# A change to a kernel

A Trainium2 kernel in raw Bass. Each change is traced through the code before it is run; then its result is given, and at the end why.

## The inputs

From the reference program:

~~~python
D_MODEL = 1024
BATCH = 1
SEQ = 256
DEPTH = 1
N_MEM = 256
D_MIX = D_MODEL
DN_HEADS = 4
DN_HEAD_DIM = 128
DN_WIDTH = DN_HEADS * DN_HEAD_DIM
CONV_WIDTH = 4
CHUNK = 64
S5_WIDTH = D_MIX - DN_WIDTH
S5_CH_PER_GROUP = 16
S5_GROUPS = S5_WIDTH // S5_CH_PER_GROUP
S5_STATE = 64
X_HEADS = 4
X_HEAD_DIM = D_MODEL // X_HEADS
D_FF = -(-8 * D_MODEL // (3 * 256)) * 256
EPS = 1e-6
OFF_Q = 0
OFF_K = OFF_Q + DN_WIDTH
OFF_V = OFF_K + DN_WIDTH
OFF_Z = OFF_V + DN_WIDTH
OFF_A = OFF_Z + DN_WIDTH
OFF_B = OFF_A + DN_HEADS
OFF_U = OFF_B + DN_HEADS
D_IN = OFF_U + S5_WIDTH
DEPTH_2 = 2
HEAD_DIM = 64
N_HEADS = D_MODEL // HEAD_DIM
N_SB_HEADS = N_HEADS // 2
N_MOBA_HEADS = N_HEADS - N_SB_HEADS
N_FOX_HEADS = N_HEADS
Q_BLOCK = 128
MOBA_BLOCK = 256
MOBA_TOPK = 3
ROPE_THETA = 10000.0
MEM_LEN = 256
XA_HEADS = 4
XA_HEAD_DIM = 64
XA_DIM = XA_HEADS * XA_HEAD_DIM
D_FF_2 = 2816
CONV_WIDTH_2 = 3
RMS_EPS = 1e-6
NEG_INF = -1e9
N_EVEN = (DEPTH_2 + 1) // 2
N_ODD = DEPTH_2 // 2
def setup_inputs(seed=0):
    out = dict(first_inputs(seed))
    for name, value in second_inputs(seed + 1).items():
        if name != "x":
            out[name + "_2"] = value
    return out
def setup_inputs(seed=0):
    import zlib
    import numpy as np
    out = dict(_drawn_inputs(seed))
    spreads = {}
    factors = {'norm_mix_g': 3.097,
     'dn_norm_g': 4.849,
     's5_a_re': 8.0,
     's5_a_im': 3.014,
     's5_b_re': 4.348,
     's5_b_im': 4.272,
     's5_c_re': 4.276,
     's5_c_im': 4.274,
     's5_log_dt': 3.15,
     's5_b_glu': 8.0,
     'norm_x_g': 8.0,
     'norm_mem_g': 8.0,
     'norm_ffn_g': 3.123,
     'norm_mix_g_2': 3.486,
     'norm_xa_g_2': 8.0,
     'norm_mem_g_2': 8.0,
     'norm_ffn_g_2': 2.951,
     'ffn_conv_b_2': 2.914,
     'final_norm_g_2': 2.791}
    for name, (base, spread) in spreads.items():
        noise = np.random.default_rng([zlib.crc32(name.encode()), seed]).standard_normal(out[name].shape)
        drawn = base * np.exp(spread * noise) if base else spread * noise
        out[name] = __import__('jax').numpy.asarray(drawn.astype(out[name].dtype))
    for name, factor in factors.items():
        out[name] = (out[name] * factor).astype(out[name].dtype)
    return out
~~~

## The kernel

This version passes the check below. Parts that the changes do not touch are left out, as marked.

~~~python
from contextlib import ExitStack
import numpy as np
import concourse.bass as bass
from concourse import mybir
P = 128
T = 256
D = 1024
KD = D // P
TT = T // P
F32, F32R, BF16, I32 = mybir.dt.float32, mybir.dt.float32r, mybir.dt.bfloat16, mybir.dt.int32
ACT = mybir.ActivationFunctionType
ALU = mybir.AluOpType
# ... lines 13 to 21 left out
LINEARS = [
    ("w_in", "fm", 8, 21), ("m_k1", "fm", 8, 2), ("m_v1", "tok", 8, 2), ("m_k0", "fm", 8, 2), ("m_v0", "tok", 8, 2),
    ("x_v", "tok", 8, 8), ("x_k", "fm", 8, 8), ("glu", "fm", 4, 4), ("w_out", "fm", 8, 8), ("x_q", "fm", 8, 8), ("x_o", "fm", 8, 8), ("ffn0", "ffn", 8, NF),
    ("ab_q", "fm", 8, 8), ("ab_k", "fm", 8, 8), ("ab_v", "tok", 8, 8), ("ab_o", "fm", 8, 8),
    ("m_q0", "fm", 8, 2), ("m_o0", "fm", 2, 8), ("ffn1", "ffn", 8, NF),
    ("fox_q", "fm", 8, 8), ("fox_k", "fm", 8, 8), ("fox_f", "fm", 8, 1), ("fox_v", "tok", 8, 8), ("fox_o", "fm", 8, 8),
    ("m_q1", "fm", 8, 2), ("m_o1", "fm", 2, 8), ("ffn2", "ffn", 8, NF),
# ... lines 29 to 33 left out
SLOTS = _n
SHAPE = {name: (k, m) for name, _, k, m in LINEARS}
KIND = {name: kind for name, kind, _, _ in LINEARS}
STEPS = [(name, j) for name in ("w_in", "m_k1", "m_v1", "m_k0", "m_v0", "x_v", "x_k")
         for j in range(SHAPE[name][0] * SHAPE[name][1] // 8)]
# ... lines 39 to 49 stand in the diff
MEM2A_AT = {21 + m // 4: range(4 * (m // 4), 4 * (m // 4) + 4) for m in (0, 4)}
MEM1_AT = {25 + i: range(2 * i, 2 * i + 2) for i in range(4)}
MEM_SUMS_AT = {6 + m: m for m in range(KD)}
PAR, _n = {}, 0
for _name, _w in [("g_mix", 8), ("g_x", 8), ("g_mem", 8), ("g_ffn", 8), ("g_fin", 8), ("g2_mix0", 8), ("g2_mix1", 8),
# ... lines 55 to 107 left out
    def inc(self, label, *events, by=1):
        sem = self.sem(label)
        self.counts[label] += by
        for e in events:
            assert e not in self.events, e
            self.events[e] = (label, self.counts[label])
        return sem, by
    def at(self, event):
        if self.known is None:
            return self.sem("first_pass"), 1
        label, value = self.known[event]
        return self.sem(label), value
    def last(self, label):
        return self.sem(label), self.counts[label]
def lo_on_pool(s):
    return s % 2 == 1 if FIRST["w_in"] < s < FIRST["glu"] else s % 3 == 2
def build(nc, io, known):
    with ExitStack() as ctx:
        sig = Signals(nc, ctx, known)
        inc, at, last = sig.inc, sig.at, sig.last
# ... lines 128 to 139 left out
        R, MR1, MR2 = (sb(n, [P, T])[:] for n in ("rstd", "mem_rstd1", "mem_rstd2"))
        RC = sb("rstd_cols", [P, 3, TT])
        SQ = sb("squares", [P, 2, T])
        HG = sb("gained", [P, 2, T])
        SMALL = sb("small", [P, 512])
# ... lines 145 to 147 left out
        bank = [PS[:, i, :] for i in range(8)]
# ... lines 149 to 168 left out
        QKV = area(0, 12, T)
        Z = area(3072, 4, T)
        U = area(4096, 4, T)
        XS = area(5120, 2, T)
        ER, EI = area(5632, 2, T), area(6144, 2, T)
        VR, VI, TR, TI = (area(6656 + 512 * i, 2, T) for i in range(4))
# ... lines 175 to 181 left out
        BRE, BIM = area(16896, 16, 32), area(17408, 16, 32)
        BBT = area(17920, 2, 4, P)
# ... lines 184 to 208 left out
        def _(sp):
# ... lines 210 to 212 left out
            for s in range(SLOTS):
                if s == 2:
                    sp.dma_start(BRE, io["b_re"]).then_inc(*inc("b_re_landed", "b_re", by=16))
                    sp.dma_start(BIM, io["b_im"]).then_inc(*inc("b_im_landed", "b_im", by=16))
                    sp.dma_start(CRE, io["c_re"]).then_inc(*inc("c_re_landed", "c_re", by=16))
                    sp.dma_start(CIM, io["c_im"]).then_inc(*inc("c_im_landed", "c_im", by=16))
                if s == 4:
                    sp.dma_start(MEM1, io["mem1"]).then_inc(*inc("mem1_landed", "mem1", by=16))
                    sp.dma_start(MEM2, io["mem2"]).then_inc(*inc("mem2_landed", "mem2", by=16))
                if s == FIRST["ffn0"] + 8:
                    sp.wait_ge(*at(("h", "f0", 0)))
                    sp.dma_start(LATE, io["late"]).then_inc(*inc("late_landed", "late", by=16))
                    sp.dma_start(POSI, io["pos"].to_broadcast([P, T])).then_inc(*inc("pos_landed", "pos", by=16))
# ... lines 226 to 233 left out
        def _(pe):
# ... lines 235 to 256 left out
            def fm(name, m, x, x_ready):
# ... lines 258 to 271 left out
            def tok_slot(name, j, x, x_ready):
# ... lines 273 to 294 left out
            def mean_square(tag, m, out=None):
                pe.wait_ge(*at(("sq", tag, m)))
                ins = mm(bank[2][:, 0:T] if out is None else out, con("ones_d", P), SQ[:, sq_slot(tag, m), :],
                         start=m == 0 and tag != "mem1", stop=m == KD - 1, skip_group_check=out is not None)
                ins.then_inc(*inc("sums_done", ("sum", tag, m)))
            def rstd_cols(tag, src, b=bank[2]):
                pe.wait_ge(*at(("r", tag)))
                for tt in range(TT):
                    ins = tp(b[:, T + 32 * tt:T + 32 * tt + 32], src[0:32, tt * P:tt * P + P], ident[0:32, 0:32])
                ins.then_inc(*inc("sums_done", ("rc_ps", tag)))
# ... lines 305 to 307 left out
            def s5_turn():
                pe.wait_ge(*at("s5_bb"))
                for c in range(2):
                    for g in range(4):
                        ins = tp(bank[3 + c][:, g * P:(g + 1) * P],
                                 (VR, VI)[c].rearrange("p a b -> p (a b)")[:, g * P:(g + 1) * P], ident)
                ins.then_inc(*inc("s5_pe", "s5_turned"))
            def s5_in(n):
                if n:
                    pe.wait_ge(*at(("s5_v", n - 1)))
                pe.wait_ge(*at("s5_bbt"))
                pe.wait_ge(*at(("u", n // 2)))
                for c in range(2):
                    for j in range(2):
                        q = 32 * ((2 * n + j) % 4)
                        ins = mm(bank[3 + j][:, c * T:(c + 1) * T], BBT[q:q + 32, c, (2 * n + j) // 4, :],
                                 U[q:q + 32, n // 2, :], start=True, stop=True)
                ins.then_inc(*inc("s5_pe", ("s5_bu", n)))
            def s5_out(n):
                if n % 2 == 0 and n:
                    pe.wait_ge(*at(("s5_y", n // 2 - 1)))
                pe.wait_ge(*at(("s5_x", n)))
                pe.wait_ge(*at("s5_cneg"))
                pe.wait_ge(*at("c_re"))
                for j in range(2):
                    t = 2 * n + j
                    q = 32 * (t % 4)
                    out = bank[2][q:q + 32, T:2 * T]
                    mm(out, CRE[:, t, :], XR[:, j, :], start=True, stop=False, tile_position=(0, q))
                    ins = mm(out, CIM[:, t, :], XI[:, j, :], start=False, stop=True, tile_position=(0, q))
                ins.then_inc(*inc("s5_pe", ("s5_c", n)))
# ... lines 339 to 344 left out
            def delta_l2(i):
                if i == 0:
                    pe.wait_ge(*at(("rc", "mem1")))
                pe.wait_ge(*at(("qk_sq", i)))
                b = take(("l2", i))
                for j in range(2):
                    ins = mm(b[:, j * T:(j + 1) * T], con("n_ones", P), XS[:, j, :], start=True, stop=True)
                ins.then_inc(*inc("delta_pe", ("l2", i)))
            def delta_gates():
                pe.wait_ge(*at("g_rows"))
                pe.wait_ge(*at("beta_rows"))
                for i in range(2):
                    b = take(("gb", i))
                    for j in range(2):
                        ins = mm(b[:, j * T:(j + 1) * T], sel(2 * i + j, 0, 4), GATE[0:4, 0, :], start=True, stop=True)
                    ins.then_inc(*inc("delta_pe", ("gb", i)))
                for step_, r in (("g_cols", 0), ("b_cols", 32)):
                    b = take(step_)
                    for c in range(2):
                        ins = mm(b[:, 4 * c:4 * c + 4], GATE[r:r + 4, r // 32, c * P:(c + 1) * P],
                                 ident[r:r + 4, r:r + 4], start=True, stop=True)
                    ins.then_inc(*inc("delta_pe", step_))
            def delta_betas():
                for i in range(2):
                    b = take(("bb", i))
                    for j in range(2):
                        ins = mm(b[:, j * T:(j + 1) * T], sel(2 * i + j, 32, 4), GATE[32:36, 1, :],
                                 start=True, stop=True)
                    ins.then_inc(*inc("delta_pe", ("bb", i)))
            def hc(i, half):
                return 2 * half + i // 2, i % 2
            def delta_kk():
                pe.wait_ge(*at(("qk_n", 3)))
                for half in range(2):
                    for what, q0 in (("kk", 4), ("qk", 0)):
                        b = take((what, half))
                        for i in range(4):
                            h, c = hc(i, half)
                            ins = mm(b[:, i * P:(i + 1) * P], QKV[:, 4 + h, c * P:(c + 1) * P],
                                     QKV[:, q0 + h, c * P:(c + 1) * P], start=True, stop=True)
                        ins.then_inc(*inc("delta_pe", (what, half)))
# ... lines 386 to 410 left out
            def delta_vt():
                for half in range(2):
                    b = take(("vt", half))
                    for i in range(4):
                        h, c = hc(i, half)
                        ins = tp(b[:, i * P:(i + 1) * P], QKV[:, 8 + h, c * P:(c + 1) * P], ident)
                    ins.then_inc(*inc("delta_pe", ("vt", half)))
                b = take("kt")
                for h in range(4):
                    ins = tp(b[:, h * P:(h + 1) * P], QKV[:, 4 + h, 0:P], ident)
                ins.then_inc(*inc("delta_pe", "kt"))
# ... lines 422 to 448 stand in the diff
                    delta_vt()
                if s in LEVEL_AT:
                    delta_y(LEVEL_AT[s])
                if s - 1 in LEVEL_AT:
                    delta_p(LEVEL_AT[s - 1])
            glu = lambda m: fm("glu", m, A, lambda k: ("glu_lo", "glu", k))
# ... lines 455 to 470 left out
            for h in range(4):
                ins = mm(b[:, h * P:(h + 1) * P], QKV[:, 4 + h, P:2 * P], S1[:, h, :], start=True, stop=True)
# ... lines 473 to 496 left out
            def residual(name, x, x_ready, tag):
                for m in range(KD):
                    fm(name, m, x, x_ready)
                    if m:
                        mean_square(tag, m - 1)
                mean_square(tag, KD - 1)
# ... lines 503 to 540 left out
            def values(tag, h, dims, v, causal, ready, probs):
                pe.wait_ge(*at(ready))
# ... lines 543 to 562 left out
            def ffn(name, tag, tag_next):
                s = FIRST[name]
                for f in range(NF + 1):
                    if f < NF:
                        for g in range(2):
# ... lines 568 to 570 left out
                            for k in range(KD):
                                if f == 0 and g == 0:
                                    pe.wait_ge(*at(("a_lo", tag, k)))
# ... lines 574 to 650 left out
        def _(act):
            do = nc.scalar.activation
            done = [0]
            def ahead(s):
                while done[0] <= min(s + SPLIT_SLOTS - 1, SLOTS - 1):
# ... lines 656 to 666 left out
            def square(tag, m, src, ready):
                act.wait_ge(*at(ready))
                if ("sq_used", tag, m) in sq_before:
                    act.wait_ge(*at(sq_before["sq_used", tag, m]))
                do(SQ[:, sq_slot(tag, m), :], src, ACT.Square).then_inc(*inc("squares", ("sq", tag, m)))
            def hi(tag, m, x, src, ready, after=None, key="a_hi"):
                act.wait_ge(*at(ready))
# ... lines 674 to 681 left out
            def step(ins):
                ins.then_inc(*inc("scalar_step"))
                act.wait_ge(*last("scalar_step"))
# ... lines 685 to 704 left out
            def s5_tables(n):
                er_, ei_ = TABLES[n % 2]
                act.wait_ge(*at(("s5_arg", n)))
                if n >= 2:
                    act.wait_ge(*at(("s5_x", n - 2)))
                do(ei_, TR, ACT.Sin, scale=SIN_2PI).then_inc(*inc("s5_act", ("s5_ei", n)))
                do(er_, TR, ACT.Abs).then_inc(*inc("s5_act", ("s5_eabs", n)))
                act.wait_ge(*at(("s5_eabs", n)))
                do(er_, er_, ACT.Sin, scale=-SIN_2PI, bias=half_pi_c).then_inc(*inc("s5_act", ("s5_e", n)))
            def conv_first(c):
                act.wait_ge(*at(("xs", c)))
                do(QKV[:, c, :], XS[:, c % 2, :], ACT.Copy, scale=par("conv_w", 36 + c)).then_inc(
                    *inc("conv_act", ("tap3", c)))
            def conv_silu(c):
                act.wait_ge(*at(("conv", c)))
                do(QKV[:, c, :], QKV[:, c, :], ACT.Silu).then_inc(*inc("conv_act", ("qkv", c)))
# ... lines 721 to 727 left out
            def tok_all(name, dst, tag, i):
                K, M = SHAPE[name]
                per = K * min(M, 4) // 8
                act.wait_ge(*at(("rc", tag)))
                for j in range(K * M // 8):
                    ahead(FIRST[name] + j)
# ... lines 734 to 747 stand in the diff
                do(RN, RN, ACT.Exp, scale=-0.5).then_inc(*inc("delta_act", ("rn", i)))
            def delta_gate_rows():
                act.wait_ge(*at("ab"))
                do(SMALL[0:4, 160:416], GATE[0:4, 0, :], ACT.Abs, bias=par("dt_bias", rows=slice(0, 4))).then_inc(
                    *inc("delta_act"))
                act.wait_ge(*last("delta_act"))
                do(SMALL[0:4, 160:416], SMALL[0:4, 160:416], ACT.Exp, scale=-1.0).then_inc(*inc("delta_act"))
                act.wait_ge(*last("delta_act"))
                do(SMALL[0:4, 160:416], SMALL[0:4, 160:416], ACT.Ln, bias=one_c[0:4, :]).then_inc(
                    *inc("delta_act", "softplus_ln"))
            def delta_exps():
                for half in range(2):
                    act.wait_ge(*at(("dt_arg", half)))
                    do(DT[:, 4 * half:4 * half + 4, :], DT[:, 4 * half:4 * half + 4, :], ACT.Exp).then_inc(
                        *inc("delta_act", ("dt_exp", half)))
                    b = turn[("gb", half)][0].rearrange("p (a b) -> p a b", a=2)
                    do(E1[:, 2 * half:2 * half + 2, :], b[:, :, P:T], ACT.Exp).then_inc(
                        *inc("delta_act", ("free", ("gb", half))))
                act.wait_ge(*at("col_args"))
                do(SMALL[:, 436:444], SMALL[:, 436:444], ACT.Exp).then_inc(*inc("delta_act", "col_exps"))
            def delta_ys(l):
                for half in range(2):
                    b = turn[("y", l, half)][0].rearrange("p (a b) -> p a b", a=4)
                    act.wait_ge(*at(("y", l, half)))
                    do(YB[:, 4 * half:4 * half + 4, :], b, ACT.Copy).then_inc(
                        *inc("delta_act", ("ys", l, half), ("free", ("y", l, half))))
            def delta_rhs():
                for half in range(2):
# ... lines 776 to 782 left out
                    ins.then_inc(*inc("delta_act", ("rhs", half), ("free", ("vt", half))))
                act.wait_ge(*at("kt"))
                for h in range(4):
                    ins = do(KDEC[:, h, :], turn["kt"][0][:, h * P:(h + 1) * P], ACT.Copy,
                             scale=SMALL[:, 436 + h:437 + h])
# ... lines 788 to 797 stand in the diff
                    square("mem1", m, MEM1[:, m, :], "mem1")
# ... lines 799 to 805 stand in the diff
                    silu_set()
                for m in MEM2A_AT.get(s, ()):
# ... lines 808 to 832 stand in the diff
                if s == VT_AT:
                    delta_rhs()
                if s == 38:
                    act.wait_ge(*at(("s5_y", 3)))
                    do(YS, YS, ACT.Gelu_apprx_tanh).then_inc(*inc("delta_act", "gelu"))
# ... lines 838 to 840 left out
            def glu_out(m):
# ... lines 842 to 844 left out
                do(SG[:, m, :], bank[t % 2][:, 0:T], ACT.Sigmoid,
                   bias=par("b_glu", m)).then_inc(*inc("delta_act", ("sg", m), ("acc", t)))
            def delta_on(i):
# ... lines 848 to 850 left out
                do(ORN[:, i % 2, :], turn[("on", i)][0][:, 0:T], ACT.Ln, bias=eps_c).then_inc(
                    *inc("delta_act", ("free", ("on", i))))
                act.wait_ge(*last("delta_act"))
                do(ORN[:, i % 2, :], ORN[:, i % 2, :], ACT.Exp, scale=-0.5).then_inc(*inc("delta_act", ("orn", i)))
            glu_out(0)
            act.wait_ge(*at("s1"))
            do(S1, turn["s1"][0].rearrange("p (a b) -> p a b", a=4), ACT.Copy).then_inc(
                *inc("delta_act", "s1s", ("free", "s1")))
            glu_out(1)
            for c in range(2):
# ... lines 861 to 863 left out
                do(OT[:, :, c * P:(c + 1) * P], turn[("o", c)][0].rearrange("p (a b) -> p a b", a=4),
                   ACT.Copy).then_inc(*inc("delta_act", ("ot", c), ("free", ("o", c))))
# ... lines 866 to 868 left out
            for i in range(4):
                if i >= 2:
                    act.wait_ge(*at(("on", i - 2)))
                do(SQ[:, i % 2, :], OT[:, i, :], ACT.Square).then_inc(*inc("delta_act", ("o_sq", i)))
# ... lines 873 to 931 left out
            def ffn(name, tag, tag_next, conv=None):
                silu_set()
                s = FIRST[name]
                for f in range(NF + 1):
                    if f < NF:
                        for g in range(2):
                            ahead(s)
                            s += 1
                            if conv is not None:
# ... lines 941 to 943 left out
                                do(FC[:, 2 * (f % 2) + g, :], FS[:, 2 * (f % 3) + g, :], ACT.Identity,
                                   scale=par(f"cw{conv}", 88 + g * NF + f), bias=par(f"cb{conv}", g * NF + f)).then_inc(
                                    *inc("ffn_conv_first", ("fc", tag, f, g)))
                        buf = FS[:, 2 * (f % 3), :] if conv is None else FC[:, 2 * (f % 2), :]
                        act.wait_ge(*at(("fs", tag, f, 0) if conv is None else ("fcv", tag, f, 0)))
# ... lines 949 to 1016 left out
            ffn("ffn2", "f2", "fin2", conv=1)
        @block.vector
        def _(dve):
            v = nc.vector
            done = [0]
            def ahead(s):
                while done[0] <= min(s + SPLIT_SLOTS - 1, SLOTS - 1):
                    n = done[0]
                    if not lo_on_pool(n):
                        dve.wait_ge(*at(("w_hi", n)))
                        v.tensor_tensor(WLO[:, n % SPLIT_SLOTS, :], RAW[:, n % RAW_SLOTS, :],
                                        WHI[:, n % SPLIT_SLOTS, :].bitcast(F32), ALU.subtract).then_inc(
                            *inc("w_lo_made", ("w_lo", n)))
                    done[0] += 1
            def step(ins, *events, label="vector_step"):
                ins.then_inc(*inc(label, *events))
                dve.wait_ge(*last(label))
            def gain(tag, m, src, g, ready=None):
                if ready:
                    dve.wait_ge(*at(ready))
# ... lines 1037 to 1040 left out
            def lo(tag, m, x, src, key=("a_hi", "a_lo")):
                dve.wait_ge(*at((key[0], tag, m)))
                v.tensor_tensor(x[1][:, m, :], src, x[0][:, m, :].bitcast(F32), ALU.subtract).then_inc(
                    *inc("input_lo", (key[1], tag, m)))
            def prepare(tag, x, src, g, ready):
                for m in range(KD + 1):
                    if m < KD:
                        gain(tag, m, src[:, m, :], g, ready)
# ... lines 1049 to 1060 left out
            step(v.tensor_scalar(f, th, 1.0 / TWO_PI, ROUND, ALU.mult, ALU.add))
            step(v.tensor_scalar(f, f, ROUND, None, ALU.subtract))
            step(v.tensor_scalar(turns, th, 1.0 / TWO_PI, None, ALU.mult))
            step(v.tensor_tensor(turns, turns, f, ALU.subtract), "s5_turns")
# ... lines 1065 to 1067 left out
            step(v.tensor_scalar(fr, er, 1.0 / 720, 1.0 / 120, ALU.mult, ALU.add))
            for coef in (1.0 / 24, 1.0 / 6, 0.5, 1.0):
                step(v.tensor_tensor(fr, fr, er, ALU.mult))
                step(v.tensor_scalar(fr, fr, coef, None, ALU.add))
            step(v.tensor_tensor(er, fr, er, ALU.mult))
            for _ in range(8):
                step(v.tensor_scalar(fr, er, 2.0, None, ALU.add))
                step(v.tensor_tensor(er, fr, er, ALU.mult))
            dve.wait_ge(*at("s5_trig"))
            nr, ni, cr, ci, den = (SMALL[:, 160 + 16 * i:176 + 16 * i] for i in range(5))
            mag = SMALL[:, 240:256]
            step(v.tensor_scalar(mag, er, 1.0, None, ALU.add), "s5_mag")
            step(v.tensor_tensor(ni, mag, sin_, ALU.mult))
            step(v.tensor_tensor(nr, er, cos_, ALU.mult))
            step(v.tensor_tensor(cr, sinh_, sinh_, ALU.mult))
            step(v.scalar_tensor_tensor(nr, cr, -2.0, nr, ALU.mult, ALU.add))
            step(v.tensor_tensor(den, a_re, a_re, ALU.mult))
            step(v.tensor_tensor(cr, a_im, a_im, ALU.mult))
            step(v.tensor_tensor(den, den, cr, ALU.add))
            step(v.reciprocal(den, den))
            step(v.tensor_tensor(cr, nr, a_re, ALU.mult))
            step(v.tensor_tensor(ci, ni, a_im, ALU.mult))
            step(v.tensor_tensor(cr, cr, ci, ALU.add))
            step(v.tensor_tensor(cr, cr, den, ALU.mult))
            step(v.tensor_tensor(ci, ni, a_re, ALU.mult))
# ... lines 1093 to 1115 stand in the diff
                step(v.tensor_scalar(TI, TR, ROUND, None, ALU.add), label="s5_vec")
                step(v.tensor_scalar(TI, TI, ROUND, None, ALU.subtract), label="s5_vec")
                v.tensor_tensor(TR, TR, TI, ALU.subtract).then_inc(*inc("s5_vec", ("s5_arg", n)))
            def s5_scan(n):
                er_, ei_ = TABLES[n % 2]
                vr_, vi_ = TURNED[n % 2]
                dve.wait_ge(*at(("s5_e", n)))
                dve.wait_ge(*at(("s5_bu", n)))
                br, bi = (PS[:, 3:5, c * T:(c + 1) * T] for c in range(2))
                if n >= 2:
                    dve.wait_ge(*at(("s5_x", n - 2)))
                v.tensor_tensor(vr_, br, er_, ALU.mult)
                v.tensor_tensor(TR, bi, ei_, ALU.mult)
                v.tensor_tensor(vi_, bi, er_, ALU.mult)
                step(v.tensor_tensor(TI, br, ei_, ALU.mult), ("s5_v", n), label="s5_vec")
                v.tensor_tensor(vr_, vr_, TR, ALU.add)
                step(v.tensor_tensor(vi_, vi_, TI, ALU.subtract), label="s5_vec")
                for z in (vr_, vi_):
                    for j in range(2):
                        r = mag[:, 2 * n + j:2 * n + j + 1].to_broadcast([P, T])
                        ins = v.tensor_tensor_scan(z[:, j, :], r, z[:, j, :], 0.0, ALU.mult, ALU.add)
                ins.then_inc(*inc("s5_vec", ("s5_z", n)))
            def s5_y(g):
                dve.wait_ge(*at(("s5_c", 2 * g + 1)))
                v.scalar_tensor_tensor(YS[:, g, :], U[:, g, :], par("s5_d", g), bank[2][:, T:2 * T],
                                       ALU.mult, ALU.add).then_inc(*inc("s5_vec", ("s5_y", g)))
            def conv(c):
                dve.wait_ge(*at(("tap3", c)))
                for j in (1, 2, 3):
                    ins = v.scalar_tensor_tensor(QKV[:, c, j:T], XS[:, c % 2, 0:T - j], par("conv_w", 12 * (3 - j) + c),
                                                 QKV[:, c, j:T], ALU.mult, ALU.add)
                    if j < 3:
                        step(ins, label="conv_vec")
                    else:
                        ins.then_inc(*inc("conv_vec", ("conv", c)))
            dve.wait_ge(*at(("r", "x")))
            def w_in_out(m):
                dve.wait_ge(*at(("w_in", m)))
                t = ACC_OF["w_in"] + m
                if m < 4:
                    dst, ev = U[:, m, :], ("u", m)
                elif m < 16:
# ... lines 1158 to 1171 stand in the diff
                    *inc("rstd_cols", ("rc", tag)))
            def scaled(name, m, dst, r, scale=1.0):
                t = ACC_OF[name] + m
                dve.wait_ge(*at((name, m)))
                v.scalar_tensor_tensor(dst, acc_bank(t), scale, r, ALU.mult, ALU.mult).then_inc(
# ... lines 1177 to 1182 left out
            def delta_norm(i):
                dve.wait_ge(*at(("rn", i)))
                v.scalar_tensor_tensor(QKV[:, 2 * i:2 * i + 2, :], QKV[:, 2 * i:2 * i + 2, :],
                                       P ** -0.5 if i < 2 else 1.0, RN, ALU.mult, ALU.mult).then_inc(
                    *inc("delta_vec", ("qk_n", i)))
            COL = SMALL[:, 420:436]
            def delta_gate_rows():
# ... lines 1190 to 1192 left out
                step(v.tensor_scalar(GATE[0:4, 0, :], GATE[0:4, 0, :], par("dt_bias", rows=slice(0, 4)), 0.0,
                                     ALU.add, ALU.max))
                step(v.tensor_tensor(GATE[0:4, 0, :], GATE[0:4, 0, :], sp_, ALU.add))
                step(v.tensor_scalar(sp_, GATE[0:4, 0, :], SMALL[0:4, 504:505], -1.0, ALU.mult, ALU.mult))
                for c in range(2):
                    s = slice(c * P, (c + 1) * P)
                    ins = v.tensor_tensor_scan(GATE[0:4, 0, s], one_c[0:4, :].to_broadcast([4, P]),
                                               SMALL[0:4, 160 + c * P:160 + (c + 1) * P], 0.0, ALU.mult, ALU.add)
                ins.then_inc(*inc("vector_step", "g_rows"))
            def delta_cols():
# ... lines 1203 to 1207 left out
                for half in range(2):
                    dve.wait_ge(*at(("gb", half)))
                    for i in range(4):
                        h, c = 2 * half + i // 2, i % 2
                        ins = v.tensor_scalar(DT[:, 4 * half + i, :],
                                              turn[("gb", half)][0][:, (h % 2) * T + c * P:(h % 2) * T + (c + 1) * P],
                                              COL[:, 8 * c + h:8 * c + h + 1], 0.0, ALU.subtract, ALU.min)
                    g_last = turn[("gb", half)][0].rearrange("p (a b) -> p a b", a=2)[:, :, P - 1]
                    v.tensor_tensor(SMALL[:, 436 + 2 * half:438 + 2 * half], g_last, COL[:, 2 * half:2 * half + 2],
                                    ALU.subtract).then_inc(*inc("delta_vec", ("dt_arg", half)))
# ... lines 1218 to 1221 left out
            mask4 = con("mask_le", P).unsqueeze(1).to_broadcast([P, 4, P])
            id4 = ident.unsqueeze(1).to_broadcast([P, 4, P])
# ... lines 1224 to 1231 left out
            def delta_kk():
                for half in range(2):
                    hs = slice(4 * half, 4 * half + 4)
                    dve.wait_ge(*at(("kk", half)))
                    step(v.tensor_tensor(LT[:, hs, :], LT[:, hs, :], four(("kk", half)), ALU.mult),
                         ("free", ("kk", half)), label="delta_vec")
                    dve.wait_ge(*at(("qk", half)))
                    step(v.tensor_tensor(AT[:, hs, :], DT[:, hs, :], four(("qk", half)), ALU.mult),
                         ("free", ("qk", half)), label="delta_vec")
            def couple(l, half):
                hs = slice(4 * half, 4 * half + 4)
                lm = con("levels", P, l * P).unsqueeze(1).to_broadcast([P, 4, P])
# ... lines 1244 to 1248 left out
            def delta_first():
                for half in range(2):
                    hs = slice(4 * half, 4 * half + 4)
                    dve.wait_ge(*at(("bk", 0, half)))
                    v.tensor_tensor(XT[:, hs, :], id4, DT[:, hs, :], ALU.subtract).then_inc(
                        *inc("delta_vec", ("xt", 0, half)))
                    dve.wait_ge(*at(("y", 0, half)))
                    v.tensor_tensor(X[:, hs, :], id4, four(("y", 0, half)), ALU.subtract).then_inc(
                        *inc("delta_vec", ("x", 1, half), ("free", ("y", 0, half))))
            def delta_x(l):
                for half in range(2):
                    hs = slice(4 * half, 4 * half + 4)
                    dve.wait_ge(*at(("p1", l, half)))
                    if l < 6:
                        dve.wait_ge(*at(("p2", l, half)))
                        v.tensor_tensor(X[:, hs, :], X[:, hs, :], four(("p2", l, half)), ALU.subtract).then_inc(
                            *inc("delta_vec", ("x", l + 1, half), ("free", ("p2", l, half))))
                    v.tensor_tensor(XT[:, hs, :], XT[:, hs, :], four(("p1", l, half)), ALU.subtract).then_inc(
# ... lines 1267 to 1272 left out
            for s, (name, j) in enumerate(STEPS):
# ... lines 1274 to 1278 left out
                for m in MEM2A_AT.get(s, ()):
                    input_part("mem2a", m, A, MEM2, "g2_mem0")
                    if m == KD - 1:
                        input_part("mem2a", KD, A, MEM2, "g2_mem0")
                for m in MEM1_AT.get(s, ()):
# ... lines 1284 to 1291 stand in the diff
                if name == "x_k":
                    scaled("x_k", j, K1[:, j, :], MR1[:])
# ... lines 1294 to 1314 stand in the diff
                if s == Y0_AT:
                    delta_first()
                    for half in range(2):
                        couple(1, half)
                if s in LEVEL_AT and LEVEL_AT[s] < 6:
# ... lines 1320 to 1332 left out
            v.tensor_tensor(QG, QKV[:, 0:4, P:T], E1, ALU.mult).then_inc(*inc("delta_vec", "qg"))
            dve.wait_ge(*at("ks"))
            dve.wait_ge(*at(("rhs", 1)))
            for h in range(4):
                ins = v.scalar_tensor_tensor(RHS[:, 2 * h + 1, :], turn["ks"][0][:, h * P:(h + 1) * P],
                                             SMALL[:, 444 + h:445 + h], RHS[:, 2 * h + 1, :], ALU.mult, ALU.add)
# ... lines 1339 to 1359 left out
            def residual(name, tag, g):
                K, M = SHAPE[name]
                for m in range(KD):
# ... lines 1363 to 1365 left out
                    step(v.tensor_tensor(H[:, m, :], H[:, m, :], acc_bank(t), ALU.add),
# ... lines 1367 to 1398 left out
            def values_lo(tag, h, dims, out0):
# ... lines 1400 to 1406 left out
                v.tensor_tensor(BL[:, s, :], src, BH[:, s, :].bitcast(F32), ALU.subtract).then_inc(
# ... lines 1408 to 1418 left out
            def ffn(name, tag, tag_next, g_next, conv=None):
# ... lines 1420 to 1422 left out
                for f in range(NF + 1):
                    if f < NF:
                        for g in range(2):
# ... lines 1426 to 1434 left out
                            if conv is not None:
# ... lines 1436 to 1439 left out
                                v.scalar_tensor_tensor(c[:, 2:T], x[:, 0:T - 2], par(f"cw{conv}", g * NF + f),
                                                       c[:, 2:T], ALU.mult, ALU.add).then_inc(
# ... lines 1442 to 1456 left out
                    if f < NF:
                        dve.wait_ge(*at(("act_hi", tag, f)))
                        v.tensor_tensor(BL[:, f % 3, :], FA[:, f % 2, :], BH[:, f % 3, :].bitcast(F32),
                                        ALU.subtract).then_inc(*inc("ffn_act_lo", ("act_lo", tag, f)))
# ... lines 1461 to 1482 left out
            step(v.tensor_scalar(RT, POSF, 1.0 / TWO_PI, ROUND, ALU.mult, ALU.add))
            step(v.tensor_scalar(RT, RT, ROUND, None, ALU.subtract))
            step(v.scalar_tensor_tensor(POSF, RT, -6.28125, POSF, ALU.mult, ALU.add))
            step(v.scalar_tensor_tensor(RT, RT, -(TWO_PI - 6.28125), POSF, ALU.mult, ALU.add))
            step(v.tensor_scalar(RT, RT, 3.1415925, -3.1415925, ALU.min, ALU.max), "rope_arg")
            cols("mx0", 0)
            def rope(name, m):
# ... lines 1490 to 1493 left out
                v.tensor_tensor(x, x, POSF, ALU.add).then_inc(*inc("rope_vec", ("roped", (name, m))))
# ... lines 1495 to 1505 left out
            for i in range(8 + 3):
                if i < 8:
# ... lines 1508 to 1511 left out
                    step(v.scalar_tensor_tensor(SBM[:, h % 2, :], bank[2 + h % 2][:, 0:384], 0.0, SBA[:, h % 2, :],
                                                ALU.max, ALU.add), label="sb_vec")
                    v.tensor_tensor(SBM[:, h % 2, :], SBM[:, h % 2, :], sb_keep, ALU.mult).then_inc(
                        *inc("sb_vec", ("sb_sp", h)))
                if 1 <= i <= 8:
                    h = i - 1
                    dve.wait_ge(*at(("sb_cum", h)))
                    v.scalar_tensor_tensor(SBA[:, h % 2, :], bank[2 + h % 2][:, 0:384], 0.0, sb_neg,
                                           ALU.min, ALU.add).then_inc(*inc("sb_vec", ("sb_arg", h)))
# ... lines 1521 to 1527 left out
            ffn("ffn1", "f1", "mx1", "g2_mix1", conv=0)
# ... lines 1529 to 1535 left out
            step(v.tensor_scalar(CQ[0:16, :], CQ[0:16, :], par("fox_b", rows=slice(0, 16)), None, ALU.add), "fox_x")
            dve.wait_ge(*at("fox_ln"))
            step(v.scalar_tensor_tensor(CK[0:16, :], CQ[0:16, :], 0.0, CK[0:16, :], ALU.min, ALU.subtract))
            step(v.tensor_tensor_scan(CQ[0:16, :], one_c[0:16, :].to_broadcast([16, T]), CK[0:16, :], 0.0,
                                      ALU.mult, ALU.add), "fox_cq")
# ... lines 1541 to 1547 left out
            ffn("ffn2", "f2", "fin2", None, conv=1)
# ... lines 1549 to 1553 left out
        def _(pool):
# ... lines 1555 to 1559 left out
            g.affine_select(out=BFC[:, 1, :], in_=BFC[:, 1, :], compare_op=ALU.is_ge, fill=NEG, base=0,
                            pattern=[[-1, P]], channel_multiplier=1).then_inc(*inc("pool_step", "bf_mask"))
            def lo_part(n):
                if lo_on_pool(n):
                    pool.wait_ge(*at(("w_hi", n)))
# ... lines 1565 to 1572 stand in the diff
                    vr_, vi_ = TURNED[n % 2]
                    pool.wait_ge(*at(("s5_z", n)))
                    if n:
                        pool.wait_ge(*at(("s5_c", n - 1)))
                    g.tensor_tensor(XR, vr_, er_, ALU.mult)
# ... lines 1578 to 1580 left out
                if s - 1 in BACK_AT:
                    n = BACK_AT[s - 1]
                    pool.wait_ge(*at(("s5_parts", n)))
                    g.tensor_tensor(XR, XR, QA, ALU.subtract)
                    g.tensor_tensor(XI, XI, QB, ALU.add).then_inc(*inc("pool_step", ("s5_x", n)))
        return sig.events
def delta_banks(bank):
    steps = [("l2", i) for i in range(4)] + [("gb", 0), ("gb", 1), "g_cols", "b_cols", ("bb", 0), ("bb", 1)]
# ... lines 1589 to 1629 left out
def sq_slot(tag, m):
    return {"mem2": 0, "mem1": 1}.get(tag, m % 2)
sq_before, hg_before = {}, {}
_tags = ["xa", "f0", "fin1", "mx0", "xa0", "f1", "mx1", "xa1", "f2", "fin2"]
_seq = [("x", m) for m in range(KD)] + [(t, m) for m in range(KD) for t in ("mem2", "mem1")]
# ... lines 1635 to 1639 left out
_tags = ["x", "mem2b", "mem2a", "mem1", "xa", "f0", "mx0", "xa0", "f1", "mx1", "xa1", "f2"]
_seq = [(t, m) for t in _tags for m in range(KD)]
for _i, (_t, _m) in enumerate(_seq):
    if _i >= 2:
        hg_before["hg_used", _t, _m] = ("a_lo", *_seq[_i - 2])
# ... lines 1645 to 1661 left out
def kernel(**inputs):
# ... lines 1663 to 1665 left out
    w_in = a["w_in"][0]
# ... lines 1667 to 1734 left out
~~~

## The check

Each version is built for the chip and then run in the instruction-level simulator with its race detector on. The run must end, and the outputs must be finite and agree with the reference within bounds. A version can fail by a data race, a semaphore race, a deadlock, NaN or inf, wrong values, a read of memory that it has not written, or a refusal by the build. The simulator fills memory that was never written with NaN and refuses most reads of bytes that still belong to an earlier tile.

## Change 1, to the kernel above

~~~diff
--- before.py
+++ after.py
@@ -39,11 +39,12 @@
 ARG_AT = {3 + 3 * n: n for n in range(8)}
 IN_AT = {4 + 3 * n: n for n in range(8)}
 SCAN_AT = {5 + 3 * n: n for n in range(8)}
+TABLES_AT = {4 + 3 * n: n for n in range(8)}
 BACK_AT = {6 + 3 * n: n for n in range(8)}
-OUT_AT = {8 + 3 * n: n for n in range(8)}
+OUT_AT = {9 + 3 * n: n for n in range(8)}
 Y_AT = {12 + 6 * g: g for g in range(4)}
 L2_AT = {25 + i: i for i in range(4)}
-GATES_AT, BETA_AT, KK_AT, Y0_AT = 29, 30, 31, 32
+GATES_AT, KK_AT, Y0_AT = 29, 30, 32
 LEVEL_AT = {33 + 2 * i: i + 1 for i in range(6)}
 VT_AT = 35
 MEM2B_AT = {6 + m: m for m in range(KD)}
@@ -422,27 +423,26 @@
             for s, (name, j) in enumerate(STEPS):
                 x, ready = {"w_in": (A, "x"), "m_k1": (B, "mem2b"), "m_v1": (B, "mem2b"), "m_k0": (A, "mem2a"),
                             "m_v0": (A, "mem2a"), "x_v": (B, "mem1"), "x_k": (B, "mem1")}[name]
+                if s - 1 in MEM_SUMS_AT:
+                    mean_square("mem2", MEM_SUMS_AT[s - 1], bank[5][:, 0:T])
+                    mean_square("mem1", MEM_SUMS_AT[s - 1], bank[5][:, T:2 * T])
+                if s in OUT_AT:
+                    s5_out(OUT_AT[s])
+                if s - 1 in L2_AT:
+                    delta_l2(L2_AT[s - 1])
+                if s == GATES_AT:
+                    delta_gates()
+                    delta_betas()
+                if s == KK_AT:
+                    delta_kk()
                 (fm if KIND[name] == "fm" else tok_slot)(name, j, x, lambda k: ("a_lo", ready, k))
-                if s == 0:
+                if s == 2:
                     s5_turn()
-                if s in MEM_SUMS_AT:
-                    mean_square("mem2", MEM_SUMS_AT[s], bank[5][:, 0:T])
-                    mean_square("mem1", MEM_SUMS_AT[s], bank[5][:, T:2 * T])
                 if s == 17:
                     rstd_cols("mem2", MR2, bank[6])
                     rstd_cols("mem1", MR1, bank[7])
                 if s in IN_AT:
                     s5_in(IN_AT[s])
-                if s in OUT_AT:
-                    s5_out(OUT_AT[s])
-                if s in L2_AT:
-                    delta_l2(L2_AT[s])
-                if s == GATES_AT:
-                    delta_gates()
-                if s == BETA_AT:
-                    delta_betas()
-                if s == KK_AT:
-                    delta_kk()
                 if s == Y0_AT:
                     delta_y(0)
                 if s == VT_AT:
@@ -734,14 +734,16 @@
                     if j % per == per - 1:
                         tok_out(name, j // per, dst, i)
             turn = delta_banks(bank)
-            def delta_l2(i):
+            def delta_l2_squares(i):
                 for j in range(2):
                     act.wait_ge(*at(("qkv", 2 * i + j)))
                 if i:
                     act.wait_ge(*at(("l2", i - 1)))
+                do(XS, QKV[:, 2 * i:2 * i + 2, :], ACT.Square).then_inc(*inc("delta_act", ("qk_sq", i)))
+            def delta_l2_norm(i):
+                act.wait_ge(*at(("l2", i)))
+                if i:
                     act.wait_ge(*at(("qk_n", i - 1)))
-                do(XS, QKV[:, 2 * i:2 * i + 2, :], ACT.Square).then_inc(*inc("delta_act", ("qk_sq", i)))
-                act.wait_ge(*at(("l2", i)))
                 do(RN, turn[("l2", i)][0].rearrange("p (a b) -> p a b", a=2), ACT.Ln, bias=eps_c, scale=-1.0).then_inc(
                     *inc("delta_act", ("free", ("l2", i))))
                 act.wait_ge(*last("delta_act"))
@@ -788,10 +790,12 @@
                 ins.then_inc(*inc("delta_act", "kdec", ("free", "kt")))
             for s, (name, j) in enumerate(STEPS):
                 ahead(s)
-                if name == "w_in" and 4 <= j < 16:
-                    conv_first(j - 4)
-                if name == "w_in" and 5 <= j < 17:
-                    conv_silu(j - 5)
+                if 5 <= s < 17:
+                    conv_first(s - 5)
+                if 7 <= s < 19:
+                    conv_silu(s - 7)
+                if s in TABLES_AT:
+                    s5_tables(TABLES_AT[s])
                 if s in MEM_SUMS_AT:
                     m = MEM_SUMS_AT[s]
                     square("mem2", m, MEM2[:, m, :], "mem2")
@@ -799,7 +803,7 @@
                 if s in MEM2B_AT:
                     m = MEM2B_AT[s]
                     hi("mem2b", m, B, HG[:, m % 2, :], ("hg", "mem2b", m))
-                if s == 14:
+                if s == 15:
                     ln_exp()
                     rstd("mem2", MR2, bank[5][:, 0:T])
                     rstd("mem1", MR1, bank[5][:, T:2 * T])
@@ -808,25 +812,25 @@
                     hi("mem2a", m, A, HG[:, m % 2, :], ("hg", "mem2a", m), after=("slot", FIRST["w_in"] + 20))
                 for m in MEM1_AT.get(s, ()):
                     hi("mem1", m, B, HG[:, m % 2, :], ("hg", "mem1", m), after=("slot", FIRST["m_v1"] + 1))
-                if s in ARG_AT:
-                    s5_tables(ARG_AT[s])
                 if s == 21:
                     act.wait_ge(*at(("z", 3)))
                     do(Z, Z, ACT.Silu).then_inc(*inc("conv_act", "silu_z"))
-                if s == 25:
+                if s == 26:
                     act.wait_ge(*at("ab"))
                     do(GATE[32:36, 1, :], GATE[32:36, 1, :], ACT.Sigmoid).then_inc(*inc("delta_act", "beta_rows"))
                     ln_exp()
                     delta_gate_rows()
+                if s - 1 in L2_AT:
+                    delta_l2_norm(L2_AT[s - 1])
                 if s in L2_AT:
-                    delta_l2(L2_AT[s])
+                    delta_l2_squares(L2_AT[s])
                 if name in ("m_v0", "m_v1") and j == 1:
                     act.wait_ge(*at(("rc", "mem2")))
                     tok_out(name, 0, VM[:, int(name[3]), :, :], 2)
                 if name == "x_v" and j % 4 == 3:
                     act.wait_ge(*at(("rc", "mem1")))
                     tok_out(name, j // 4, V1, 1)
-                if s == GATES_AT:
+                if s == GATES_AT + 1:
                     delta_exps()
                 if s in LEVEL_AT:
                     delta_ys(LEVEL_AT[s])
@@ -1093,23 +1097,24 @@
             step(v.tensor_tensor(nr, nr, a_im, ALU.mult))
             step(v.tensor_tensor(ci, ci, nr, ALU.subtract))
             step(v.tensor_tensor(ci, ci, den, ALU.mult))
-            dve.wait_ge(*at("b_re"))
-            dve.wait_ge(*at("b_im"))
-            crb, cib = (a.unsqueeze(2).to_broadcast([P, 16, 32]) for a in (cr, ci))
-            w = [x.rearrange("p a b -> p (a b)").rearrange("p (a b) -> p a b", a=16) for x in (VR, VI, TR, TI)]
-            v.tensor_tensor(w[0], BRE, crb, ALU.mult)
-            v.tensor_tensor(w[2], BIM, cib, ALU.mult)
-            v.tensor_tensor(w[1], BIM, crb, ALU.mult)
-            step(v.tensor_tensor(w[3], BRE, cib, ALU.mult))
-            v.tensor_tensor(w[0], w[0], w[2], ALU.subtract)
-            v.tensor_tensor(w[1], w[1], w[3], ALU.add).then_inc(*inc("vector_step", "s5_bb"))
-            dve.wait_ge(*at("s5_turned"))
-            for c in range(2):
-                ins = v.tensor_copy(BBT[:, c, :, :], bank[3 + c][:, :].rearrange("p (a b) -> p a b", a=4))
-            ins.then_inc(*inc("vector_step", "s5_bbt"))
+            def s5_input_matrix():
+                dve.wait_ge(*at("b_re"))
+                dve.wait_ge(*at("b_im"))
+                crb, cib = (a.unsqueeze(2).to_broadcast([P, 16, 32]) for a in (cr, ci))
+                w = [x.rearrange("p a b -> p (a b)").rearrange("p (a b) -> p a b", a=16) for x in (VR, VI, TR, TI)]
+                v.tensor_tensor(w[0], BRE, crb, ALU.mult)
+                v.tensor_tensor(w[2], BIM, cib, ALU.mult)
+                v.tensor_tensor(w[1], BIM, crb, ALU.mult)
+                step(v.tensor_tensor(w[3], BRE, cib, ALU.mult))
+                v.tensor_tensor(w[0], w[0], w[2], ALU.subtract)
+                v.tensor_tensor(w[1], w[1], w[3], ALU.add).then_inc(*inc("vector_step", "s5_bb"))
+            def s5_channel_major():
+                dve.wait_ge(*at("s5_turned"))
+                for c in range(2):
+                    ins = v.tensor_copy(BBT[:, c, :, :], bank[3 + c][:, :].rearrange("p (a b) -> p a b", a=4))
+                ins.then_inc(*inc("vector_step", "s5_bbt"))
             def s5_arg(n):
-                if n:
-                    dve.wait_ge(*at(("s5_e", n - 1)))
+                dve.wait_ge(*at(("s5_e", n - 1) if n else "s5_bb"))
                 for j in range(2):
                     ins = v.tensor_scalar(TR[:, j, :], con("trow", T), turns[:, 2 * n + j:2 * n + j + 1], None, ALU.mult)
                 step(ins, label="s5_vec")
@@ -1158,14 +1163,14 @@
                     dst, ev = XS[:, m % 2, :], ("xs", m - 4)
                 elif m < 20:
                     dst, ev = Z[:, m - 16, :], ("z", m - 16)
+                if 6 <= m < 16:
+                    dve.wait_ge(*at(("conv", m - 6)))
                 if m < 20:
                     v.tensor_tensor(dst, acc_bank(t), R[:], ALU.mult).then_inc(*inc("w_in_out", ev, ("acc", t)))
                 else:
                     v.tensor_tensor(GATE[0:4, 0, :], acc_bank(t)[0:4, :], R[0:4, :], ALU.mult)
                     v.tensor_tensor(GATE[32:36, 1, :], acc_bank(t)[32:36, :], R[32:36, :], ALU.mult).then_inc(
                         *inc("w_in_out", "ab", ("acc", t)))
-                if 5 <= m < 17:
-                    conv(m - 5)
             def cols(tag, i, b=bank[2]):
                 dve.wait_ge(*at(("rc_ps", tag)))
                 v.tensor_copy(RC[:, i, :], b[:, T:T + 64].rearrange("p (a b) -> p a b", a=2)[:, :, 0]).then_inc(
@@ -1284,8 +1289,18 @@
                     input_part("mem1", m, B, MEM1, "g_mem")
                     if m == KD - 1:
                         input_part("mem1", KD, B, MEM1, "g_mem")
+                if 6 <= s < 18:
+                    conv(s - 6)
+                if s in ARG_AT:
+                    s5_arg(ARG_AT[s])
+                if s in SCAN_AT:
+                    s5_scan(SCAN_AT[s])
+                if s == 3:
+                    s5_channel_major()
                 if name == "w_in":
                     w_in_out(j)
+                if s == 1:
+                    s5_input_matrix()
                 if name in ("m_k0", "m_k1"):
                     l = int(name[3])
                     scaled(name, j, KM[:, l, j, :], MR2[:])
@@ -1294,21 +1309,17 @@
                 if s == 17:
                     cols("mem2", 2, bank[6])
                     cols("mem1", 1, bank[7])
-                if s in ARG_AT:
-                    s5_arg(ARG_AT[s])
-                if s in SCAN_AT:
-                    s5_scan(SCAN_AT[s])
                 if s in Y_AT:
                     s5_y(Y_AT[s])
-                if s in L2_AT:
-                    delta_norm(L2_AT[s])
-                if s == GATES_AT - 1:
+                if s - 1 in L2_AT:
+                    delta_norm(L2_AT[s - 1])
+                if s == GATES_AT - 2:
                     delta_gate_rows()
                 if s == GATES_AT:
                     delta_cols()
-                if s == BETA_AT:
+                if s == GATES_AT + 1:
                     delta_decays()
-                if s == KK_AT:
+                if s == KK_AT + 1:
                     delta_kk()
                     for half in range(2):
                         couple(0, half)
@@ -1565,8 +1576,10 @@
                     g.tensor_tensor(WLO[:, n % SPLIT_SLOTS, :], RAW[:, n % RAW_SLOTS, :],
                                     WHI[:, n % SPLIT_SLOTS, :].bitcast(F32), ALU.subtract).then_inc(
                         *inc("w_lo_pool", ("w_lo", n)))
+            lo_part(1)
             for s in range(SLOTS):
-                lo_part(s)
+                if s + 2 < SLOTS:
+                    lo_part(s + 2)
                 if s in BACK_AT:
                     n = BACK_AT[s]
                     er_, ei_ = TABLES[n % 2]
~~~

### Trace

**Step 1. Hunks in order.**
- Schedule tables: TABLES_AT = 4+3n is new, OUT_AT goes from 8+3n to 9+3n, BETA_AT disappears, and KK_AT goes from 31 to 30.
- PE loop: mem sums (bank 5), s5_out (bank 2, upper half), l2, gates, betas and kk move in front of the slot's matmuls. Sums and l2 come one slot later. s5_turn (banks 3 and 4) moves from s=0 to s=2.
- ACT: delta_l2 is split into squares (XS) and norm (RN).
- ACT: conv_first and conv_silu run at s=c+5 and s=c+7. s5_tables runs at 4+3n. rstd moves from 14 to 15. The sigmoid and `delta_gate_rows` (GATE, SMALL[0:4,160:416]) move from 25 to 26. delta_exps runs at 30.
- DVE setup: the s5 input matrix (VR, VI, TR, TI) moves to s=1 and the BBT copy to s=3. s5_arg(0) waits on s5_bb.
- DVE w_in_out: a wait on conv(m-6) is added, and the conv call is taken out.
- DVE loop: conv(s-6), s5_arg and s5_scan now run before w_in_out. delta_norm runs one slot later, gate rows at 27, decays at 30, and kk at 31.
- Pool: `lo_part(1)` comes first, then lo_part(s+2).

**Step 2. Convolution buffers.** XS has two slots. xs c is written at DVE s=c+4, read by `conv_first(c)` at ACT s=c+5, then by conv(c) at DVE s=c+6.
- c=0: xs0 is written at s=4, and tap3 0 on ACT at s=5. conv(0) on DVE at s=6 precedes w_in_out(6), which reuses slot 0 and waits on ("conv",0).
- c=5: w_in_out(11) waits on conv(5), which waited on tap3 5.
- c=11: conv runs at s=17, and silu at ACT s=18.
- Does m=16 need the guard? Its destination is Z, so it does not.

ACT's later XS squares at s=25 follow its own wait on ("conv",11).

**Step 3. s5 input matrix.** cr and ci lie in SMALL[:,192:224]. They now stay live to s=1, and no printed line writes them before then. s5_bb is signalled at DVE s=1, s5_turn runs on PE after slot 2, and the BBT copy at DVE s=3. s5_in(0) on PE at s=4 waits on "s5_bbt". s5_arg(0) overwrites TR and TI only after DVE's wait on "s5_bb". scan(0) overwrites VR or banks' readers only after DVE waited on s5_turned. This closes.

**Step 4. s5 pipeline.** n=0: arg 3, tables 4, in 4, scan 5, back 6 and 7, out 9. n=4: arg 15, tables and in 16, scan 17, back 18 and 19, out 21. n=7: arg 24, tables and in 25, scan 26, back 27 and 28, out 30.
- Could Pool's wait on s5_c(n-1) at s=6+3n cycle with s5_out(n-1), now in front of slot 6+3n? That call needs s5_x(n-1), made by Pool at 3n+4, so there is no cycle.
- s5_y(3) at DVE s=30 needs s5_c(7), issued on PE before slot 30.

**Step 5. Mem sums.** PE issues sum m in front of slot 7+m, after square m on ACT at s=6+m. The last is in front of slot 14, and rstd is at ACT s=15. In bank 5, mem2 m=0 has start and mem1 has none. The pair stays adjacent, so mem1's columns find clear bits and overwrite, as the Trainium skill's PSUM page describes for groups sharing a bank.

**Step 6. l2.** squares(0) are at ACT 25, the matmul on PE in front of 26, and norm(0) at ACT 26. squares(1) wait on l2 0 before overwriting XS. norm(1) waits on ("qk_n",0) before overwriting RN. The wait that left squares is carried by norm, where it is needed.

**Step 7. SMALL.** The ACT write that moved is `do(SMALL[0:4, 160:416], GATE[0:4, 0, :], ACT.Abs, ...)`, followed by Exp and Ln on the same bytes. The printed `mag = SMALL[:, 240:256]` lies inside that range for partitions 0–3. s5_scan(n) reads `mag[:, 2 * n + j:...]`. For n=7 this is columns 254 and 255, at DVE s=26. Is the read ordered with the write?

Before the change, the write was at ACT s=25. At s=26 DVE handles mem1 parts 2 and 3 (MEM1_AT 25+i). The printed `lo` waits on a_hi from ACT, and the a_hi of part 2 is produced at ACT s=26, after ACT's s=25 work. The weight split in DVE's ahead(26) likewise waits on an ACT step of that round when its index is even. The write therefore preceded the read. The values in eight entries were overwritten, but in a fixed order, which bounds can absorb. The body of input_part and the value of SPLIT_SLOTS are left out.

**Step 8. The same pair after the change.** ACT s=26 issues ahead(26), tables (none), hi("mem1",2) and hi("mem1",3), then the `s == 26` block: wait "ab", sigmoid, Abs, Exp, Ln on SMALL. DVE s=26 does ahead(26), the mem1 parts, then `s5_scan(26)` with n=7.
- Does DVE wait on ACT's gate rows before the scan? The scan waits on s5_e 7 (ACT s=25), s5_bu 7 (PE after slot 25) and s5_x 5. w_hi and a_hi of this round both precede the s=26 block on ACT. softplus_ln is waited on only at DVE s=27.
- Does ACT wait on the scan? "ab" comes from w_in_out(20). The hi waits are on hg from DVE's input part, before the scan. ahead(26) concerns slots up to 25. s5_z 7 is waited on by Pool at s=27.

Neither direction is closed. The engines run independent streams, so the ACT write and the DVE read of SMALL[0:4,254:256] are unordered.

**Step 9. Gates and banks.** PE issues delta_gates and delta_betas in front of slot 29, while ACT's delta_exps is at s=30 behind ahead(30), which likely needs slot 29. If ("bb",0) takes a bank that ("gb",0) must free, this is a cycle. A similar question holds for the four kk and qk banks in front of slot 30. The lines of delta_banks are left out, so this stays undecided.

**Step 10. Pool look-ahead.** Slot 0 is not on Pool, lo_part(1) is explicit, and s+2 covers the rest. Each waits on w_hi(n). No cycle appears in steps 4 to 6.

**Step 11. Weighing.** Step 8 rests on printed column ranges and waits: moving the gate rows from 25 to 26 puts them beside scan(7) with nothing between. The bank cycle of step 9 would stop the run earlier or at the build, but it needs an unseen assignment. The forecast is a data race on SMALL between ACT's softplus and DVE's last s5 scan.

Verdict before the run: it fails with a data race (chance of passing: 17 in 100).

### Result

The version failed with a data race.

~~~text
RaceCondition: Single-core race (core 0)
READ(small) without proper synchronization with prior op WRITE(small) which is Activation instruction #149, but this READ is only synchronized with Activation instructions through #145.
Prior Instruction I-11598 : ACT Activation wait:S[delta_act]>=3 out=[dt.float32@small_set+160:[[512, 4], [1, 256]]] in=[dt.float32@small_set+160:[[512, 4], [1, 256]], 0, -1, 0] func=ActivationFunctionType.Exp  update:S[delta_act]++1
Current Instruction I-14741 : DVE TensorScalarPtr wait:S[s5_vec]>=58 out=[dt.float32@k1_set+1024:[[2048, 128], [1, 256]]] in=[dt.float32@small_set+254:[[512, 128], [0, 256]], 0, dt.float32@k1_set+1024:[[2048, 128], [1, 256]]] op0=AluOpType.mult reverse0=False op1=AluOpType.add reverse1=False apply_transpose=False is_tensor_scalar_addr=False is_scalar_tensor_tensor=True is_tensor_tensor_scan=True negate_second_output=False 
~~~

## Trying a fix

Step 8 found this: the write is ACT's Exp #149 on `small_set+160`, rows 0–3; the read is DVE's scan from `small_set+254`, synchronised only through #145. A wait on `("s5_z", 7)` before Abs closes it and preserves `mag` for every scan.

~~~diff
--- before.py
+++ after.py
@@ -751,4 +751,5 @@
             def delta_gate_rows():
                 act.wait_ge(*at("ab"))
+                act.wait_ge(*at(("s5_z", 7)))
                 do(SMALL[0:4, 160:416], GATE[0:4, 0, :], ACT.Abs, bias=par("dt_bias", rows=slice(0, 4))).then_inc(
                     *inc("delta_act"))
~~~

All scan reads of `mag` now precede Abs, Exp and Ln. Scan 7 needs `("s5_e", 7)` from ACT at 25, slot 25 on PE and the mem1 parts, whose `hi` calls precede the gate block, so the printed waits form no cycle. The remaining risk is step 9: `delta_betas` in front of slot 29 may need a bank that `delta_exps` frees at 30; the assignment is left out. Chance of passing: 73 in 100.

The patched version deadlocked.

~~~text
DeadlockException: Deadlock detected!
simulate(): machine quiescent with 32 timeline(s) still parked — deadlock:
  core 0 I-11661: parked on SemWait { wait: SyncWait { sync_type: semaphore, id: 125, ant_name: Some("product_done"), wait_mode: sem_ge_imm, wait_value: Some(32), wait_reg: None }, receive_overhead_ns: 8 }
  core 0 I-11663: parked on DeviceAcquire { device: Engine { engine: Activation, component: WAIT_STAGE }, role: OTHER, parts: DeviceParts { mask: 65535, mode: 0 } }
  core 0 I-11664: parked on DeviceAcquire { device: Engine { engine: Activation, component: WAIT_STAGE }, role: OTHER, parts: DeviceParts { mask: 65535, mode: 0 } }
  core 0 I-11666: parked on DeviceAcquire { device: Engine { engine: Activation, component: WAIT_STAGE }, role: OTHER, parts: DeviceParts { mask: 65535, mode: 0 } }
[cut]
~~~

### A second try, on top of the first

The race is gone and ACT is past the added wait; a deadlock it hid now shows, the one step 9 left open. ACT is parked on `product_done` at 32. The parked ids 11663, 11664 and 11666 fit `delta_exps`: two Exps, a wait, another Exp. So 11661 is likely the split in `ahead(30)`, waiting for slot 29. The message is cut before PE. In front of slot 29 PE now also runs `delta_betas()`, whose `take(("bb", i))` likely needs a `("gb", half)` bank that `delta_exps`, behind `ahead(30)`, must free. The change moved the betas from after slot 30 to before slot 29. A repair can let slot 29 precede that take. Issuing the betas in front of slot 30 does so; moving `delta_exps` to 29 would drop its order after slot 29.

~~~diff
--- before.py
+++ after.py
@@ -433,4 +433,5 @@
                 if s == GATES_AT:
                     delta_gates()
+                if s == GATES_AT + 1:
                     delta_betas()
                 if s == KK_AT:
~~~

Slot 29 no longer stands behind the betas, so `ahead(30)` and `delta_exps` can run and free the gb banks. The turn order stays gates, betas, kk, and `delta_decays` at DVE 30 reads the betas after `s5_y(3)`, whose `s5_out(7)` comes first on PE. The risks are the four kk and qk turns in front of slot 30, if fewer than four banks serve them, and overlaid areas now written before `s5_out(7)`. Chance of passing: 66 in 100.

The patched version passed the check.

The run shows neither the race nor the deadlock: scan 7 finishes reading `mag` before ACT's Abs, and slot 29 no longer stands behind the betas; the patched version was not run on a chip. The second try guessed at `delta_banks` and at which ids are `delta_exps`; its passing fits that guess, but prints neither the banks nor the calls behind those ids. The softplus gives up its overlap with scan 7, and the betas one slot of their advance. The kk and qk turns in front of slot 30 pass too.

## Why change 1 failed

In the passing kernel the gate block ran at ACT s=25, ahead of `delta_l2(0)`. DVE's `delta_norm(0)` at s=25 waited on `("rn", 0)`, so all three writes were finished before scan 7 at s=26. That fixed the order, but scan 7 read overwritten decays on partitions 0 to 3. The change moved the gate block to ACT s=26, behind that round's `hi` calls, and `delta_norm(0)` behind the scan, so no wait that DVE makes before scan 7 covers the block. The added wait restores an order and also keeps the decays intact.

The rule for the race comes from the message and from the Trainium skill's "Trainium Architecture — The Big Picture": engines are ordered only by semaphores. A chip could be harmed too: the scan could use Abs results above 1 as decays (not run).

The second fault has another rule: an in-order engine must not take a buffer in front of work that the buffer's release waits for. Before the change the betas were issued after slot 30 and `delta_exps` ran at ACT s=29, so PE had issued slot 29 before it asked for the betas' banks. That these banks wait for `delta_exps` is inferred from the second try, since `delta_banks` is left out.

The trace in hindsight. Step 8 decided the first run: columns 254 and 255, partitions 0 to 3, with no wait in either direction.

Step 7 rested on left-out lines, the body of `input_part` and `SPLIT_SLOTS`, for the old order. It missed the printed protection: `delta_norm(0)` at DVE s=25 waiting on `("rn", 0)`, which ACT produced after the Ln. Its remark that the old kernel overwrote eight entries (4 partitions × 2 columns) holds.

Step 9's first doubt was real: the run after the race was cured deadlocked, and issuing the betas in front of slot 30 ended it. The bank assignment itself stays unseen. Its second doubt, the four kk and qk turns in front of slot 30, did not come true in the patched version. Step 11 expected a bank cycle to stop the run earlier or at the build; the race was reported first and hid it, so a reported race did not clear step 9.

To carry over. When a block that writes shared scratch on one engine is moved to another slot, list the column ranges still live there and find the wait that orders each remaining reader on another engine. When a call such as `delta_norm(0)` moves behind that reader, check what its wait was ordering besides its own operands. When a call that takes a bank moves in front of a slot, check that what frees the bank does not wait for that slot.
